# A change to a kernel

A Trainium2 kernel in Tile. Each change is traced through the code before it is run; then its result is given, and at the end why.

## The inputs

From the reference program:

~~~python
D_MODEL = 1024
BATCH = 1
SEQ = 1024
DEPTH = 1
CHUNK = 64
EPS = 1e-6
SSM_WIDTH = 512
SSM_GROUP = 16
SSM_GROUPS = SSM_WIDTH // SSM_GROUP
SSM_STATE = 64
DT_MIN = 1e-3
DT_MAX = 1e-1
ATT_HEADS = 8
HEAD_DIM = 128
ATT_WIDTH = ATT_HEADS * HEAD_DIM
Q_BLOCK = 128
N_BRANCHES = 2
IN_SPLITS = (
    SSM_WIDTH,
    SSM_WIDTH + ATT_WIDTH,
    SSM_WIDTH + 2 * ATT_WIDTH,
    SSM_WIDTH + 3 * ATT_WIDTH,
    SSM_WIDTH + 3 * ATT_WIDTH + ATT_HEADS,
    SSM_WIDTH + 3 * ATT_WIDTH + ATT_HEADS + D_MODEL,
)
IN_COLS = SSM_WIDTH + 3 * ATT_WIDTH + ATT_HEADS + N_BRANCHES * D_MODEL
PEER_HEADS = 8
PEER_KEYS = 128
PEER_EXPERTS = PEER_KEYS * PEER_KEYS
PEER_QUERY = 256
PEER_HALF = PEER_QUERY // 2
PEER_TOPK = 16
TOKEN_BLOCK = 128
kernel_name = "hybrid_s5_fox_peer_block"
~~~

The reference program's inputs, by name, type and shape:

~~~text
x: float32 [1, 1024, 1024]
mix_norm_g: float32 [1, 1024]
w_in: float32 [1, 1024, 5640]
ssm_a_re: float32 [1, 32, 64]
ssm_a_im: float32 [1, 32, 64]
ssm_log_step: float32 [1, 32]
ssm_b_re: float32 [1, 32, 64, 16]
ssm_b_im: float32 [1, 32, 64, 16]
ssm_c_re: float32 [1, 32, 16, 64]
ssm_c_im: float32 [1, 32, 16, 64]
ssm_d: float32 [1, 512]
ssm_w_glu: float32 [1, 512, 2048]
fox_forget_bias: float32 [1, 8]
q_norm_g: float32 [1, 128]
k_norm_g: float32 [1, 128]
w_out: float32 [1, 1024, 1024]
ffn_norm_g: float32 [1, 1024]
peer_w_query: float32 [1, 1024, 2048]
peer_sub_keys: float32 [1, 8, 2, 128, 128]
peer_u: float32 [1, 16384, 1024]
peer_v: float32 [1, 16384, 1024]
~~~

## The kernel

This version passes the check below. Parts that the changes do not touch are left out, as marked.

~~~python
import math
from contextlib import ExitStack, contextmanager
import concourse.bass as bass
import concourse.tile as tile
from concourse import mybir
from concourse._compat import with_exitstack
import concourse._compat as _compat
def _warn_once_fixed(msg, *args, **kwargs):
    kwargs.pop("level", None)
    pass
_compat.warn_once_per_call_stack = _warn_once_fixed
_compat.log.warn_once_per_call_stack = _warn_once_fixed
try:
    import concourse.bass as _b
    _b.log.warn_once_per_call_stack = _warn_once_fixed
except Exception:
    pass
FT = mybir.dt.float32
FR = mybir.dt.float32r
BF = mybir.dt.bfloat16
I32 = mybir.dt.int32
U32 = mybir.dt.uint32
AF = mybir.ActivationFunctionType
OP = mybir.AluOpType
AX = mybir.AxisListType.X
DVE, PE = mybir.EngineType.DVE, mybir.EngineType.PE
S = 1024
D = 1024
P = 128
GROUPS = ((0, 512), (512, 512))
DENSE = (1, 2, 3, 4, 5)
GATHERED = (0, 6, 7)
H = 8
L = 8
CH = 16
EPS = 1e-6
BESIDE = {"first": (0, 0), "att": (3, 1), "score": (0, 1), "resp": (3, 2),
          "branch": (4, 3), "glu": (1, 3), "out": (3, 4), "norm": (1, 2), "mix": (0, 0)}
SETUP, SCAN = 2, 3
PUMP_ACT, PUMP_ROW = 1.0, 5.1
BATCH = 32
NCAND = 60
PASSES = ((0, 0), (0, 1), (1, 0))
def passes(n, late=0):
    first = [z for z in PASSES if not z[late]]
    return [(k, *z) for k in range(n) for z in first] + [(k, *z) for k in range(n) for z in PASSES if z[late]]
@with_exitstack
def kernel_body(ctx: ExitStack, tc: tile.TileContext, x, w_in, w_f, w_query, w_out, w_glu,
# ... lines 49 to 51 left out
    const = ctx.enter_context(tc.tile_pool(name="const", bufs=1))
    dram = ctx.enter_context(tc.tile_pool(name="dram", bufs=1, space=bass.MemoryType.DRAM))
    psum = ctx.enter_context(tc.tile_pool(name="psum", bufs=1, space=bass.MemoryType.PSUM))
    def mm_bank(shape, dtype=FT):
        return psum.tile(shape, dtype, name="mm", bufs=2)
    def tp_bank(shape, dtype=FT):
        return psum.tile(shape, dtype, name="tp", bufs=2)
    idf = const.tile([P, P], FT)
    idb = const.tile([P, P], BF)
    later = const.tile([P, P], BF)
    with tc.tile_pool(name="setup", bufs=1) as sp:
        jp = sp.tile([P, P], I32)
        nc.gpsimd.iota(jp, pattern=[[1, P]], base=0, channel_multiplier=-1)
        nc.vector.tensor_scalar(idf, jp, 0.0, None, op0=OP.is_equal)
        nc.vector.tensor_copy(idb, idf)
        nc.vector.tensor_scalar(later, jp, 0.0, -1e30, op0=OP.is_gt, op1=OP.mult)
    none = const.tile([4, P], BF)
    nc.vector.memset(none, 0.0)
    iota = const.tile([P, P], FT)
    nc.gpsimd.iota(iota, pattern=[[1, P]], base=0, channel_multiplier=0,
                   allow_small_or_imprecise_dtypes=True)
    iotb = const.tile([P, 16], BF)
    nc.vector.tensor_copy(iotb, iota[:, :16])
    def row_bcast(pool, name, src, n, parts=P):
        t = pool.tile([parts, n], FT, name=name)
        nc.sync.dma_start(t, bass.AP(tensor=src.tensor, offset=src.offset, ap=[[0, parts], [1, n]]))
        return t
    qg = const.tile([P, 1], FT)
    kg = const.tile([P, 1], FT)
    fb = const.tile([H, 1], FT)
    def load_constants():
        for t, src in ((qg, q_g), (kg, k_g), (fb, f_bias)):
            nc.sync.dma_start(t, src)
        nc.vector.tensor_scalar(qg, qg, float(P) ** -0.5, None, op0=OP.mult)
    cum_end = const.tile([H, 1], FT)
    nc.vector.memset(cum_end, 0.0)
    s_carry = const.tile([P, 2, 16], FT)
    nc.vector.memset(s_carry, 0.0)
    d_u = dram.tile([S, 512], FT, name="d_u")
    d_ck = dram.tile([H, 4, S], FT, name="d_ck")
    d_cq = dram.tile([H, 4, S], FT, name="d_cq")
    d_k = [dram.tile([P, 2, S], FT, name=f"d_k{h}") for h in range(H)]
    d_v = [dram.tile([P, S // P, 2, P], FT, name=f"d_v{h}") for h in range(H)]
    d_m = [dram.tile([P, H, n], FT, name=f"d_m{g}") for g, (_, n) in enumerate(GROUPS)]
    d_sm = dram.tile([P, 32, 256], FT, name="d_sm")
    d_t = [dram.tile([P, H, n], FT, name=f"d_t{g}") for g, (_, n) in enumerate(GROUPS)]
    d_s2 = dram.tile([P, 4, 8, P], FT, name="d_s2")
    d_uT = [dram.tile([P, 16, 2, n // L], FT, name=f"d_uT{g}") for g, (_, n) in enumerate(GROUPS)]
    d_X = [dram.tile([P, 2, n // L, 16], FT, name=f"d_X{g}") for g, (_, n) in enumerate(GROUPS)]
    d_sw = dram.tile([P, 16, 2, P], FT, name="d_sw")
    d_sc = [dram.tile([2, P, 16, P], FT, name=f"d_sc{n}") for n in range(2)]
    d_bb = dram.tile([2, P, 16, CH], FT, name="d_bb")
    d_x = [dram.tile([P, D], FT, name=f"d_x{b}") for b in range(S // P)]
    d_h = [dram.tile([P, D], FT, name=f"d_h{b}") for b in range(S // P)]
    N1 = DENSE[0] * P
    d_hT = dram.tile([P, 8, 2, GROUPS[0][1] - N1], FT, name="d_hT")
    d_s = [dram.tile([P, 2, H, 2, 16], FT, name=f"d_s{b}") for b in range(S // P)]
    @contextmanager
    def in_order(engine):
        traced = nc.cur_bb.bb.instructions
        n = len(traced)
        yield
        traced = nc.cur_bb.bb.instructions
        behind = next((i for i in reversed(traced[:n]) if i.engine == engine), None)
        for i in traced[n:]:
            if i.engine == engine:
                if behind is not None:
                    tc.add_manual_dep(i, behind.name, mybir.DependencyInfo(
                        mybir.DependencyClass.NoSync, mybir.DependencyReason.DATA), reason="in_order")
                behind = i
    def rsqrt(pool, out_, m):
        t = pool.tile(list(m.shape), FT, name="rsq_t", bufs=2)
        nc.vector.tensor_scalar(out_.bitcast(I32), m.bitcast(I32), -0.5, 1597463007.0,
                                op0=OP.mult, op1=OP.add)
        for _ in range(3):
            nc.vector.scalar_tensor_tensor(t, out_, -0.5, out_, op0=OP.mult, op1=OP.mult)
            nc.vector.tensor_mul(t, t, m)
            nc.vector.scalar_tensor_tensor(out_, t, 1.5, out_, op0=OP.add, op1=OP.mult)
    def top16(v, best, at):
        for k in range(0, 16, 8):
            nc.vector.max(best[:, k:k + 8], v)
            nc.vector.max_index(at[:, k:k + 8], best[:, k:k + 8], v)
            if k == 0:
                nc.vector.match_replace(v, best[:, 0:8], v, -3.0e38)
    def transposed(dst, src):
        for half in range(2):
            pt = tp_bank([P, 4, P])
            for i in range(4):
                c = half * 4 + i
                nc.tensor.transpose(pt[:, i, :], src[:, c * P:(c + 1) * P], idf)
            hi = dst[:, half * 4:half * 4 + 4, 0, :]
            nc.scalar.activation(hi, pt, AF.Copy)
            nc.vector.tensor_sub(dst[:, half * 4:half * 4 + 4, 1, :], pt, hi)
    def stacked(dst, src, halves=slice(0, 2), groups=slice(0, 16)):
        for j, gh in enumerate(range(2)[halves]):
            for i in range(2):
                nc.sync.dma_start(dst[i * 64:(i + 1) * 64, j], src[i, gh * 64:(gh + 1) * 64, groups])
    def s5_setup():
        G2 = 16
        with tc.tile_pool(name="s5set", bufs=1, side="right") as sp:
            def load(name, src, shape):
                t = sp.tile(shape, FT, name=name)
                nc.sync.dma_start(t, src)
                return t
# ... lines 156 to 162 left out
            def small(name):
                return sp.tile([P, G2], FT, name=name)
            def ts(o, i, a, b=None, op0=OP.mult, op1=OP.add):
                if b is None:
                    nc.vector.tensor_scalar(o, i, a, None, op0=op0)
                else:
                    nc.vector.tensor_scalar(o, i, a, b, op0=op0, op1=op1)
            def stt(o, a, s, b, op0, op1):
                nc.vector.scalar_tensor_tensor(o, a, s, b, op0=op0, op1=op1)
            MAGIC = 12582912.0
            en, er, eq = small("en"), small("er"), small("eq")
            ei = sp.tile([P, G2], I32, name="ei")
# ... lines 175 to 230 left out
            lp = sp.tile([P, 2, 9, G2], FT, name="lp")
# ... lines 232 to 272 left out
            bbr, bbi = sp.tile(big, FT, name="bbr"), sp.tile(big, FT, name="bbi")
            tb = sp.tile(big, FT, name="tb")
# ... lines 275 to 282 left out
            def lam(part, lo, n):
                v = lp[:, part, lo:lo + n, :].rearrange("p n g -> p g n")
                return v[:, :, :, None].to_broadcast([P, G2, n, CH])
            def over(v, n):
                return v[:, :, None, :].to_broadcast([P, G2, n, CH])
            cor = sp.tile([P, G2, 9, CH], FT, name="cor")
            coi = sp.tile([P, G2, 9, CH], FT, name="coi")
            tc9 = sp.tile([P, G2, 9, CH], FT, name="tc9")
# ... lines 291 to 302 left out
            win = sp.tile([P, 2, G2, 8, CH], FT, name="win")
# ... lines 304 to 314 left out
            for g0 in range(0, G2, 2):
# ... lines 316 to 320 left out
                wt = sp.tile([P, 2, 2, P], FT, name="wt", bufs=2)
# ... lines 322 to 324 left out
            bb = sp.tile([P, 2, G2, CH], FT, name="bb")
            stacked(bb, d_bb)
            rep = sp.tile([P, 2, G2, 8, CH], FT, name="win")
            for gh in range(2):
                nc.vector.tensor_copy(rep[:, gh], over(bb[:, gh], 8))
            for g0 in range(0, 32, 4):
                gh, gg = divmod(g0, 16)
                co = sp.tile([P, 1, 4, P], FT, name="co", bufs=2)
# ... lines 333 to 337 left out
                kz = sp.tile([P, 4, 256], FT, name="kz", bufs=2)
# ... lines 339 to 348 left out
    lam_re = const.tile([P, 8, 2, 16], FT)
    lam_im = const.tile([P, 8, 2, 16], FT)
# ... lines 351 to 353 left out
    left = [0.0, 0.0]
    def pump(n, m=0):
        for i, (work, k) in enumerate(((pending, n), (gating, m))):
            left[i] += k
            while left[i] >= 1 and work:
                left[i] -= 1
                if next(work[0], True):
                    work.pop(0)
            if not work:
                left[i] = 0.0
    def front(g):
        t0, GT = GROUPS[g]
        NB, NC, B0 = GT // P, GT // L, t0 // P
        last_group = g + 1 == len(GROUPS)
        def hl_tile():
            return fe.tile([P, 8, 2, GT], FR, name="hT")
        def inverse_root(pool, o, m):
            nc.vector.tensor_scalar(m, m, 1.0 / D, EPS, op0=OP.mult, op1=OP.add)
            rsqrt(pool, o, m)
        def unit(src, part, kk=8):
            pump(*BESIDE[part])
            if g == 0 and part == "att":
                for _ in range(SETUP):
                    next(setup, None)
            parts = []
            for k0 in range(0, kk, 4):
                ws = fe.tile([P, 4, 2, 256], FR, name="ws", bufs=4)
                if g == 0:
                    raw = wp.tile([P, 4, 256], FT, name="wraw", bufs=2)
                    nc.sync.dma_start(raw, src[:, k0:k0 + 4, :])
                    nc.scalar.activation(ws[:, :, 0, :], raw, AF.Copy)
                    nc.vector.tensor_sub(ws[:, :, 1, :], raw, ws[:, :, 0, :])
                    kept = dram.tile([P, 4, 2, 256], FT, name=f"d_w{len(split)}")
                    nc.sync.dma_start(kept, ws.bitcast(FT))
                    split.append(kept)
                else:
                    nc.sync.dma_start(ws.bitcast(FT), split.pop(0))
                parts.append(ws)
            return parts
        def by_token(o, act, w, b, late=1):
            for n, (k, i, j) in enumerate(passes(8, late)):
                nc.tensor.matmul(o, act[:, k, i, b * P:(b + 1) * P], w[k // 4][:, k % 4, j, :],
                                 start=(n == 0), stop=(n == 23))
        def by_column(o, act, w, c, kk=8):
            for n, (k, i, j) in enumerate(passes(kk)):
                nc.tensor.matmul(o, w[k // 4][:, k % 4, i, c * P:(c + 1) * P], act[:, k, j, :],
                                 start=(n == 0), stop=(n == 3 * kk - 1))
        hT = hl_tile()
        with tc.tile_pool(name=f"nrm{g}", bufs=1, side="right", reuse_waits="tile") as sp:
            xs = []
            ms = sp.tile([P, NB], FT, name="ms")
            rs = sp.tile([P, NB], FT, name="rs")
            for b in range(NB):
                xb = sp.tile([P, D], FT, name="xb", bufs=NB)
                nc.sync.dma_start(xb, x[t0 + b * P:t0 + (b + 1) * P, :])
                sq = sp.tile([P, D], FT, name="sq", bufs=NB)
# ... lines 410 to 414 left out
            for b in range(NB):
                inverse_root(sp, rs[:, b:b + 1], ms[:, b:b + 1])
                hb = sp.tile([P, D], FT, name="sq", bufs=NB)
                nc.vector.scalar_tensor_tensor(hb, xs[b], rs[:, b:b + 1], gmix, op0=OP.mult, op1=OP.mult)
                transposed(hT[:, :, :, b * P:(b + 1) * P], hb)
        yield
        with tc.tile_pool(name=f"fg{g}", bufs=1, side="left", reuse_waits="tile") as sp:
            wf = sp.tile([P, 8, H], FT, name="wf")
            nc.sync.dma_start(wf, w_f)
            wfs = sp.tile([P, 8, 2, H], FR, name="wfs")
# ... lines 425 to 432 left out
            lg = sp.tile([H, GT], FT, name="lg")
            nc.vector.tensor_scalar(lg, pf, fb, None, op0=OP.add)
            ab = sp.tile([H, GT], FT, name="ab")
# ... lines 436 to 439 left out
            ones = sp.tile([H, GT], FT, name="ones")
            nc.vector.memset(ones, 1.0)
            cum = sp.tile([H, GT], FT, name="cum")
            nc.vector.tensor_tensor_scan(cum, ones, lg, cum_end, op0=OP.mult, op1=OP.add)
            nc.vector.tensor_copy(cum_end, cum[:, GT - 1:GT])
            rows = sp.tile([H, 5, GT], FR, name="rows")
# ... lines 446 to 454 left out
        with tc.tile_pool(name=f"upr{g}", bufs=1, side="right", reuse_waits="tile") as sp:
            for c in range(2):
                w = unit(w_in[c], "first")
                for b in range(NB):
                    pp = mm_bank([P, 256])
                    by_token(pp, hT, w, b)
                    ut = sp.tile([P, 256], FT, name="ut", bufs=2)
                    nc.scalar.activation(ut, pp, AF.Copy)
                    nc.sync.dma_start(d_u[t0 + b * P:t0 + (b + 1) * P, c * 256:(c + 1) * 256], ut)
        HC = 2 * NC
        def load_chunks(pool):
            uc = pool.tile([HC, L, 256], FT, name="uc")
            for e in range(2):
                nc.sync.dma_start(uc[e * NC:(e + 1) * NC], d_u[t0:t0 + GT, e * 256:(e + 1) * 256]
                                  .rearrange("(c t) n -> c t n", t=L))
            return uc
        def scan():
            with tc.tile_pool(name=f"scan{g}", bufs=1, side="right", reuse_waits="tile") as ip:
                uc = load_chunks(ip)
                up = ip.tile([HC, 16, L, CH], FT, name="up")
                uT = ip.tile([P, 16, 2, NC], FT, name="uT")
                swt = []
                for k0 in range(0, 16, 8):
                    sw = ip.tile([P, 8, 2, P], FT, name="sw", bufs=2)
                    nc.sync.dma_start(sw, d_sw[:, k0:k0 + 8])
                    swt.append(sw)
                X = ip.tile([P, 2, NC + 1, 16], FT, name="X")
                nc.vector.tensor_copy(up, uc.rearrange("c t (q h) -> c q t h", q=16))
                for q0 in range(0, 16, 4):
                    pt = tp_bank([P, 4, 2, NC])
                    for q in range(4):
                        nc.tensor.transpose(pt[:, q].rearrange("p e c -> p (e c)"),
                                            up[:, q0 + q].rearrange("c t h -> c (t h)"), idf[:HC, :HC])
                    nc.scalar.activation(uT[:, q0:q0 + 4], pt, AF.Copy)
                nc.sync.dma_start(d_uT[g], uT)
                nc.vector.tensor_copy(X[:, :, 0], s_carry)
                for g0 in range(0, 16, 2):
                    pt = psum.tile([P, 2, 2, NC], FT, name="S", bufs=2)
                    for gg in range(2):
                        e, k = divmod(g0 + gg, 8)
                        for gh in range(2):
                            for i in range(2):
                                nc.tensor.matmul(pt[gh * 64:gh * 64 + 64, gg, i, :],
                                                 swt[e][:, k, i, gh * 64:gh * 64 + 64],
                                                 uT[:, 2 * k + gh, e, :], start=True, stop=True)
                    nc.scalar.activation(X[:, :, 1:, g0:g0 + 2].rearrange("p i c g -> p g i c"), pt, AF.Copy)
                shape = [P, 8, 2, 16]
                def advance(to, re, im, state, swapped):
                    t1 = ip.tile(shape, FT, name="t1", bufs=2)
                    t2 = ip.tile(shape, FT, name="t2", bufs=2)
                    nc.vector.tensor_mul(t1, re, state)
                    nc.vector.tensor_mul(t2, im, swapped)
                    nc.vector.tensor_add(to, to, t1)
                    nc.vector.tensor_add(to, to, t2)
                one_re = lam_re[:, 0:1].to_broadcast(shape)
                one_im = lam_im[:, 0:1].to_broadcast(shape)
                runs = X[:, :, 1:].rearrange("p i (s j) g -> p s j i g", s=8)
                for j in range(1, NC // 8):
                    advance(runs[:, :, j], one_re, one_im, runs[:, :, j - 1], runs[:, :, j - 1, ::-1, :])
                for s0 in range(0, NC, 8):
                    s = X[:, :, s0:s0 + 1].rearrange("p i s g -> p s i g")
                    advance(X[:, :, s0 + 1:s0 + 9].rearrange("p i s g -> p s i g"), lam_re, lam_im,
                            s.to_broadcast(shape), s[:, :, ::-1, :].to_broadcast(shape))
                nc.vector.tensor_copy(s_carry, X[:, :, NC])
                nc.sync.dma_start(d_X[g], X[:, :, :NC])
        if g:
            scan()
            yield
        ap_ctx = ExitStack()
        sp = ap_ctx.enter_context(tc.tile_pool(name=f"att{g}", bufs=1, side="left", reuse_waits="tile"))
        pj = apart[0] if g else sp
        for hp in range(4):
# ... lines 527 to 530 left out
            raws = []
            ss = pj.tile([P, 2, NB, 2], FT, name="ss", bufs=2)
            rs = pj.tile([P, 2, NB, 2], FT, name="rs", bufs=2)
            for qk in range(2):
                w = unit(w_in[2 + 4 * qk + hp], "att")
                raw = pj.tile([P, NB, 2, P], FT, name="qkraw", bufs=2)
                for b in range(NB):
# ... lines 538 to 540 left out
                    for h in range(2):
                        sq = pj.tile([P, P], FT, name="sq")
# ... lines 543 to 547 left out
            for qk, gv in ((0, qg), (1, kg)):
                raw = raws[qk]
                nc.vector.tensor_mul(raw, raw, rs[:, qk, :, :, None].to_broadcast([P, NB, 2, P]))
                xT = sp.tile([P, 2, 2, GT], FR, name=("qT", "kT")[qk])
# ... lines 552 to 562 left out
            vs = sp.tile([P, 2, NB, 2, P], FR, name="vs")
# ... lines 564 to 568 left out
            if not last_group:
                for h in range(2):
                    nc.sync.dma_start(d_k[2 * hp + h][:, :, t0:t0 + GT], kT[:, h].bitcast(FT))
                    nc.sync.dma_start(d_v[2 * hp + h][:, B0:B0 + NB], vs[:, h].bitcast(FT))
            wg = unit(w_in[18 + hp], "att")
            for h in range(2):
                hd = 2 * hp + h
                n_keys = t0 + GT
                rk = sp.tile([4, S], FR, name="rk")
                nc.gpsimd.dma_start(rk[:, :n_keys], d_ck[hd, :, :n_keys])
                rq = sp.tile([4, GT], FR, name="rq")
                nc.gpsimd.dma_start(rq, d_cq[hd, :, t0:t0 + GT])
                keys = [(kT[:, h], t0)]
                if g:
                    kp = sp.tile([P, 2, t0], FR, name="kp")
                    nc.gpsimd.dma_start(kp, d_k[hd][:, :, :t0])
                    vp = sp.tile([P, B0, 2, P], FR, name="vp")
# ... lines 586 to 588 left out
                for b in range(NB):
                    ps = psum.tile([P, S], FT, name="S", bufs=2)
# ... lines 591 to 602 left out
                    nm = sp.tile([P, 1], FT, name="nm", bufs=4)
                    nc.vector.tensor_reduce(nm, ps[:, :n], axis=AX, op=OP.max, negate=True)
                    pr = sp.tile([P, n], FT, name=f"pr{b}")
                    sm = sp.tile([P, 1], FT, name="sm", bufs=4)
                    nc.scalar.activation(pr, ps[:, :n], AF.Exp, bias=nm, accum_out=sm)
                    ri = sp.tile([P, 1], FT, name="ri", bufs=4)
                    nc.vector.reciprocal(ri, sm)
                    nc.vector.tensor_scalar(pr, pr, ri, 2.0, op0=OP.mult, op1=OP.mult)
                    probs.append(pr)
                    pump(*BESIDE["score"])
                pa = mm_bank([P, GT])
                by_column(pa, hT, wg, h)
                ta = sp.tile([P, GT], FT, name="ta")
                nc.scalar.activation(ta, pa, AF.Tanh, scale=0.5)
                po = psum.tile([P, GT], FT, name="S", bufs=2)
                for kb in range(B0 + NB):
# ... lines 619 to 622 left out
                    pT = sp.tile([P, 2, GT], FR, name="pT", bufs=2)
# ... lines 624 to 634 left out
                nc.sync.dma_start(d_m[g][:, hd, :], ta)
        ap_ctx.close()
        ap_ctx = ExitStack()
        sp = ap_ctx.enter_context(tc.tile_pool(name=f"ssm{g}", bufs=1, side="left", reuse_waits="tile"))
        dsk = sp.tile([HC, 256], FT, name="dsk")
        for e in range(2):
            nc.sync.dma_start(dsk[e * NC:(e + 1) * NC],
                              bass.AP(tensor=d_skip.tensor, offset=d_skip.offset + e * 256, ap=[[0, NC], [1, 256]]))
        uc = load_chunks(sp)
        nc.vector.tensor_mul(uc, uc, dsk[:, None, :].to_broadcast([HC, L, 256]))
        ip_ctx = ExitStack()
        ip = ip_ctx.enter_context(tc.tile_pool(name=f"resp{g}", bufs=1, side="left", reuse_waits="tile"))
        uT = ip.tile([P, 16, 2, NC], FT, name="uT")
        nc.sync.dma_start(uT, d_uT[g])
        X = ip.tile([P, 2, NC, 16], FT, name="X")
        stacked(X, d_X[g].rearrange("p i c g -> i p c g"), groups=slice(0, NC))
        for k0 in range(0, 8, 4):
            smt = ip.tile([P, 2, 2, 4, P], FT, name="sw", bufs=3)
            nc.sync.dma_start(smt.rearrange("p a b k m -> p (a b) k m"), d_s2[:, :, k0:k0 + 4, :])
            sct = ip.tile([P, 2, 2, 4, P], FT, name="sw", bufs=3)
            for e in range(2):
                stacked(sct[:, :, e], d_sc[1], groups=slice(8 * e + k0, 8 * e + k0 + 4))
            for gh in range(2):
                pump(*BESIDE["resp"])
                pt = mm_bank([P, 4, 2, NC])
                for k in range(4):
                    for e in range(2):
                        nc.tensor.matmul(pt[:, k, e, :], smt[:, gh, e, k, :], uT[:, 2 * (k0 + k) + gh, e, :],
                                         start=True, stop=False)
                        nc.tensor.matmul(pt[:, k, e, :], sct[:, gh, e, k, :], X[:, gh, :, 8 * e + k0 + k],
                                         start=False, stop=True)
                yg = ip.tile([P, 4, HC], FT, name="yg", bufs=2)
                nc.scalar.activation(yg, pt.rearrange("p k e c -> p k (e c)"), AF.Copy)
                pb = tp_bank([HC, 4, L, CH])
                for k in range(4):
                    nc.tensor.transpose(pb[:, k].rearrange("c t h -> c (t h)"), yg[:, k, :], idf)
                dst = uc.rearrange("c t (k b h) -> c t k b h", b=2, h=CH)[:, :, k0:k0 + 4, gh, :]
                nc.vector.tensor_add(dst, dst, pb.rearrange("c k t h -> c t k h"))
        ip_ctx.close()
        ip = ap_ctx.enter_context(tc.tile_pool(name=f"glu{g}", bufs=1, side="left", reuse_waits="tile"))
        yT = ip.tile([P, 4, 2, GT], FR, name="yT")
        for cb in range(2):
            yf = ip.tile([P, 2, NC, L], FT, name="yf", bufs=2)
            for l0 in range(0, L, 4):
                pt = tp_bank([P, 4, 2, NC])
                for t in range(4):
                    nc.tensor.transpose(pt[:, t].rearrange("p e c -> p (e c)"),
                                        uc[:, l0 + t, cb * P:(cb + 1) * P], idf[:HC, :HC])
                nc.scalar.activation(yf.rearrange("p e c t -> p t e c")[:, l0:l0 + 4], pt, AF.Gelu_apprx_tanh)
            for e in range(2):
                yv = yf[:, e].rearrange("p c t -> p (c t)")
                nc.vector.tensor_copy(yT[:, 2 * e + cb, 0, :], yv)
                nc.vector.tensor_sub(yT[:, 2 * e + cb, 1, :], yv, yT[:, 2 * e + cb, 0, :])
        for q in range(4):
            w = unit(w_in[14 + q], "branch")
            pg = psum.tile([P, 2, GT], FT, name="S", bufs=2)
            for c in range(2):
                by_column(pg[:, c, :], hT, w, c)
                t = sp.tile([P, GT], FT, name="tsg", bufs=2)
                nc.scalar.activation(t, pg[:, c, :], AF.Tanh, scale=0.5)
                nc.sync.dma_start(d_t[g][:, 2 * q + c, :], t)
        mT = hl_tile()
        for q in range(4):
# ... lines 698 to 700 left out
            for c in range(2):
                pg = mm_bank([P, GT])
                by_column(pg, yT, wgate, c, 4)
                t = ip.tile([P, GT], FT, name="tg", bufs=2)
                nc.scalar.activation(t, pg, AF.Tanh, scale=0.5)
                ts = ip.tile([P, GT], FT, name="ts", bufs=2)
# ... lines 707 to 710 left out
            for c in range(2):
                mg = ip.tile([P, GT], FT, name="mg", bufs=2)
# ... lines 713 to 720 left out
        with tc.tile_pool(name=f"mix{g}", bufs=1, side="left", reuse_waits="tile") as sp:
            h2T = sp.tile([P, 8, 2, GT], FR, name="h2T")
            nx = ExitStack()
            mp = nx.enter_context(tc.tile_pool(name=f"res{g}", bufs=1, side="left", reuse_waits="tile"))
            gffn = row_bcast(mp, "gffn", g_ffn, D)
            xs = []
            for b in range(NB):
                xb = mp.tile([P, D], FT, name="xb", bufs=NB)
# ... lines 729 to 738 left out
            ms = mp.tile([P, NB], FT, name="ms")
            rs = mp.tile([P, NB], FT, name="rs")
            for b in range(NB):
                nc.sync.dma_start(d_x[B0 + b], xs[b])
                sq = mp.tile([P, D], FT, name="sq", bufs=2)
                nc.scalar.activation(sq, xs[b], AF.Square, accum_out=ms[:, b:b + 1])
            for b in range(NB):
                inverse_root(mp, rs[:, b:b + 1], ms[:, b:b + 1])
                hb = mp.tile([P, D], FT, name="sq", bufs=2)
# ... lines 748 to 756 left out
            sp = nx.enter_context(tc.tile_pool(name=f"query{g}", bufs=1, side="left", reuse_waits="tile"))
            tops = [sp.tile([P, 2, H, 2, 16], FT, name="tops", bufs=NB) for _ in range(NB)]
# ... lines 759 to 763 left out
            for h in range(H):
                w = unit(w_query[h], "mix")
                sk = sp.tile([P, 2, P], FT, name="sk", bufs=2)
                nc.sync.dma_start(sk, sub_keys[:, 2 * h:2 * h + 2, :])
                qs = []
                for c in range(2):
                    pq = mm_bank([P, GT])
                    by_column(pq, h2T, w, c)
                    q = sp.tile([P, GT], FT, name="q", bufs=2)
                    nc.scalar.activation(q, pq, AF.Copy)
                    qs.append(q)
                for b in range(0, NB, 2):
# ... lines 776 to 780 left out
                    sc = sp.tile([P, 2, 2, P], FT, name="sc", bufs=2)
# ... lines 782 to 789 left out
    SEGS = ((0, 1, 0, 16), (1, 2, 16, 8), (3, 5, 32, 4), (8, 8, 52, 1))
    def select(b, gathers):
        top = ep.tile([P, 2, H, 2, 16], FT, name="top")
        nc.sync.dma_start(top, d_s[b])
        sv, si = top[:, 0], top[:, 1].bitcast(U32)
        sf = ep.tile([P, H, 2, 16], BF, name="sf")
        nc.vector.tensor_copy(sf, si)
        cs = ep.tile([P, H, NCAND], FT, name="cs")
# ... lines 798 to 802 left out
        bs = ep.tile([P, H, 16], FT, name="bs")
        pi = ep.tile([P, P], U32, name="pi")
        for h in range(H):
            top16(cs[:, h, :], bs[:, h, :], pi[:, h * 16:(h + 1) * 16])
        ps = ep.tile([P, 2, P], U32, name="ps")
        ab = ep.tile([P, 2, P], FT, name="ab")
        q = ep.tile([P, 2, P], FT, name="pq")
# ... lines 810 to 822 left out
        ah = ep.tile([P, 2, P], BF, name="ps")
        nc.vector.tensor_copy(ah, ab)
        e = ep.tile([P, 2, P], FT, name="pq")
        for c in range(2):
            for h0 in range(0, H, 4):
                hs = slice(h0, h0 + 4)
                shape = [P, 4, 16, 16]
                eq = ep.tile(shape, BF, name="top")
# ... lines 831 to 835 left out
        if gathers:
            gt = ep.tile([P, H, 16], FT, name="gt", bufs=2)
        else:
            gt = ep.tile([P, H, 16], FT, name="cs")
        nc.vector.tensor_sub(gt, bs, bs[:, :, 0:1].to_broadcast([P, H, 16]))
        nc.scalar.activation(gt, gt, AF.Exp)
        z = ep.tile([P, H], FT, name="z")
# ... lines 843 to 848 left out
        if gathers:
            idx = ep.tile([P, P], I32, name="idx", bufs=2)
# ... lines 851 to 854 left out
    def turned(e, gt, pool):
        pt = tp_bank([P, 3, P])
        for i, v in enumerate((e[:, 0], e[:, 1], gt)):
            nc.tensor.transpose(pt[:, i, :], v, idf)
        eT = pool.tile([P, 3, P], FT, name="eT", bufs=1)
        nc.scalar.activation(eT, pt, AF.Copy)
        return eT
    def experts(b, idx, gt):
        h2 = gp.tile([P, D], FT, name="h2")
        nc.sync.dma_start(h2, d_h[b])
        acc = gp.tile([P, D], FT, name="acc")
        nc.sync.dma_start(acc, d_x[b])
        dots = gp.tile([P, P], FT, name="dots")
# ... lines 868 to 873 left out
        def fetch(table, k):
            r = rows[table, k] = row_tile()
            at = idx[:, k:k + 1]
            if table:
                if k % BATCH == 0:
                    second[0] = gp.tile([P, BATCH], I32, name="second", bufs=2)
                    nc.vector.tensor_scalar(second[0], idx[:, k:k + BATCH], 1.0, None, op0=OP.add)
                at = second[0][:, k % BATCH:k % BATCH + 1]
            nc.gpsimd.indirect_dma_start(out=r, out_offset=None, in_=halves,
                                         in_offset=bass.IndirectOffsetOnAxis(ap=at, axis=0))
        def use(table, k):
# ... lines 885 to 890 left out
            if (k + 1) % BATCH == 0:
                of = slice(k + 1 - BATCH, k + 1)
                dt = dots[:, of]
                t = gp.tile([P, BATCH], FT, name="t")
# ... lines 895 to 911 left out
    def gathered():
        for i, b in enumerate(GATHERED):
            if i and i + 1 < len(GATHERED):
                chosen.append(select(GATHERED[i + 1], True))
            yield from experts(b, *chosen[i])
    row_pools = []
    row_at = [0]
    def row_tile():
        n = sum(m for _, m in row_pools)
        i = row_at[0] % n
        row_at[0] += 1
        for p, m in row_pools:
            if i < m:
                return p.tile([P, D], FT, name="r", bufs=m)
            i -= m
    ND = len(DENSE)
    TD = ND * P
    TH = TD // 2
    CF = 2
    C4 = 4
    C8 = 8
    TG = 16
    TS = 4
    LAG = 16
    AHEAD = tuple(r for r in range(P) if r % 4 == 3)
    d_g = [dram.tile([n, P, TD // TG, C4, TG], FT, name=f"d_g{i}") for i, n in enumerate((CF, P // C4 - CF))]
    d_a = dram.tile([len(AHEAD), P, TD], FT, name="d_a")
    dense_ctx, gates_ctx = ExitStack(), ExitStack()
    dense_hT = []
    def gates(b, sp, bufs, found, then):
# ... lines 942 to 945 left out
        def marks(t1):
            shape = [P, TS, P]
            one = sp.tile(shape, FT, name="one", bufs=3)
            two = sp.tile(shape, FT, name="two", bufs=3)
            for i, v in enumerate((one, two)):
                nc.vector.tensor_tensor(v, iota[:, None, :].to_broadcast(shape),
                                        eT[:, i, t1:t1 + TS, None].to_broadcast(shape), op=OP.is_equal)
            for t in range(TS):
                nc.scalar.activation(two[:, t, :], two[:, t, :], AF.Copy, scale=eT[:, 2, t1 + t:t1 + t + 1])
            made.append((one, two))
        marks(0)
        marks(TS)
        for t0 in range(0, P, TG):
            sg = sp.tile([P, P // C4, C4, TG], FT, name="sg", bufs=bufs)
# ... lines 960 to 975 left out
    def first_gates():
        sp = gates_ctx.enter_context(tc.tile_pool(name="gates0", bufs=1, side="right"))
        blocks = [b for b in DENSE if b * P < GROUPS[0][1]]
        found = select(blocks[0], False)
        for _ in range(LAG):
            yield
        for b in blocks[1:]:
            found = yield from gates(b - 1, sp, 2, found, lambda: select(b, False))
        yield from gates(blocks[-1], sp, 2, found, lambda: None)
    def dense_input(h2T):
        dp = dense_ctx.enter_context(tc.tile_pool(name="dhT", bufs=1, side="right"))
        hT = dp.tile([P, 8, 2, TD], FR, name="dhT")
        n0 = GROUPS[0][1] - N1
        nc.gpsimd.dma_start(hT[:, :, :, :n0], d_hT)
        for k in range(8):
            nc.gpsimd.dma_start(hT[:, k, :, n0:], h2T[:, k, :, :TD - n0])
        dense_hT.append(hT)
    def dense():
        hT = dense_hT[0]
        dctx = dense_ctx
        row_pools.append((dctx.enter_context(tc.tile_pool(name="rows1", bufs=1, side="right")), 2))
        dn = dctx.enter_context(tc.tile_pool(name="dense", bufs=1, side="left", reuse_waits="tile"))
        def act(r):
            parts = []
            for k0 in range(0, 8, 4):
                raw = dn.tile([P, 4, P], FT, name="uraw", bufs=3)
                nc.sync.dma_start(raw, ut[r, :, k0:k0 + 4, :])
                us = dn.tile([P, 4, 2, P], FR, name="us", bufs=3)
# ... lines 1004 to 1006 left out
            ag = dn.tile([P, TD], FT, name="ag", bufs=3)
# ... lines 1008 to 1016 left out
        vp = dctx.enter_context(tc.tile_pool(name="values", bufs=1, side="left", reuse_waits="tile"))
        early = [vp.tile([P, 2, TD], FR, name="w", bufs=C8) for _ in range(1)]
        def last_gates(sp):
            found = select(last_blocks[0], False)
            for _ in range(LAG):
                yield
            for b in last_blocks[1:]:
                found = yield from gates(b - 1, sp, 2, found, lambda: select(b, False))
            yield from gates(last_blocks[-1], sp, 2, found, lambda: chosen.append(select(GATHERED[1], True)))
        with tc.tile_pool(name="gates", bufs=1, side="left", reuse_waits="tile") as sp:
# ... lines 1027 to 1032 left out
        op = dctx.enter_context(tc.tile_pool(name="output", bufs=1, side="left", reuse_waits="tile"))
        acc = op.tile([P, ND, D], FT, name="acc")
        for r0 in range(0, P, C8):
            ws = []
            for r in range(r0, r0 + C8):
                pump(PUMP_ROW)
                if r % C4 == 0:
                    gs = op.tile([P, TD // TG, C4, TG], FT, name="gs", bufs=2)
                    nc.sync.dma_start(gs, d_g[r // C4 >= CF][r // C4 % CF if r // C4 < CF else r // C4 - CF])
                if r in AHEAD:
                    ag = dn.tile([P, TD], FT, name="ag", bufs=3)
# ... lines 1044 to 1046 left out
                w = early.pop() if early else vp.tile([P, 2, TD], FR, name="w", bufs=C8)
# ... lines 1048 to 1052 left out
            for dh in range(2):
                pv = [psum.tile([P, 2, 512], FT, name="S", bufs=2) for _ in range(ND // 2)]
# ... lines 1055 to 1057 left out
                for i, w in enumerate(ws):
                    r = r0 + i
                    raw = vp.tile([P, 512], FT, name="vraw", bufs=2)
                    c0 = D + dh * 512
                    nc.sync.dma_start(raw, uv[r * P:(r + 1) * P, c0:c0 + 512])
                    vs = vp.tile([P, 2, 512], FR, name="vs", bufs=2)
# ... lines 1064 to 1084 left out
    fe = fe_ctx.enter_context(tc.tile_pool(name="fe", bufs=1, side="left", reuse_waits="tile"))
    wp_ctx = ExitStack()
    wp = wp_ctx.enter_context(tc.tile_pool(name="wraw", bufs=1, side="right"))
# ... lines 1088 to 1096 left out
    ep = ctx.enter_context(tc.tile_pool(name="ep", bufs=1, side="right"))
    gp = ctx.enter_context(tc.tile_pool(name="gp", bufs=1, side="right"))
    row_pools.append((gp, 4))
    apart.append(apart_ctx.enter_context(tc.tile_pool(name="apart", bufs=1, side="right")))
# ... lines 1101 to 1107 left out
_OUT = ((1, 1024, 1024), "float32")
# ... lines 1109 to 1112 left out
    def units(w, k):
        return c(w.reshape(k, 128, -1, 256).transpose(2, 1, 0, 3))
    w = a["w_in"]
    wi = np.concatenate([w[:, :3584], w[:, 3592:]], axis=1)
    def states(v):
        return c(v.reshape(16, 2, 64, -1).transpose(1, 2, 0, 3).reshape(128, 16, -1))
# ... lines 1119 to 1142 left out
def kernel(**inputs):
# ... lines 1144 to 1150 left out
    for name, a in _layout(inputs).items():
        arrays[f"in_{name}_dram"] = a
        args.append(nc.dram_tensor(f"in_{name}_dram", a.shape, _mybir.dt.from_np(a.dtype),
# ... lines 1154 to 1156 left out
    o = nc.dram_tensor("out_0_dram", shape, dt, kind="ExternalOutput").ap()
# ... lines 1158 to 1163 left out
~~~

## The check

Each version is built for the chip and then run in the instruction-level simulator with its race detector on. The run must end, and the outputs must be finite and agree with the reference within bounds. A version can fail by a data race, a semaphore race, a deadlock, NaN or inf, wrong values, a read of memory that it has not written, or a refusal by the build. The simulator fills memory that was never written with NaN and refuses most reads of bytes that still belong to an earlier tile. Tile gives a tile its slot at its first write; tiles of one tag take their slots in the order in which the code first writes them, while other ready work may be reordered; a deadlock over slots is found when the kernel is built. The race detector takes semaphore waits and drains, with what follows from them, as order. Queue order serves between TensorE's matmuls and transposes, except in the row-tile case below; on another engine it does not order a compute instruction's write after an earlier compute instruction's read, whatever the distance. It also counts as data races, when nothing orders them, two engines on one PSUM bank and 32-partition quadrant, reads included; two matmuls from different row tiles of one tiling mode into one bank and quadrant; and two Pool instructions in which different Q7 cores both read or both write the same 16 partitions, the cores being counted from each operand's start partition. A wait on an engine's compute instruction covers its earlier compute instructions. Most reads of SBUF or PSUM bytes last written under another tensor's name are refused, padding included.

## Change 1, to the kernel above

~~~diff
--- before.py
+++ after.py
@@ -35,7 +35,7 @@
 CH = 16
 EPS = 1e-6
 BESIDE = {"first": (0, 0), "att": (3, 1), "score": (0, 1), "resp": (3, 2),
-          "branch": (4, 3), "glu": (1, 3), "out": (3, 4), "norm": (1, 2), "mix": (0, 0)}
+          "branch": (4, 3), "glu": (1, 4), "out": (4, 4), "norm": (1, 2), "mix": (0, 0)}
 SETUP, SCAN = 2, 3
 PUMP_ACT, PUMP_ROW = 1.0, 5.1
 BATCH = 32
@@ -97,6 +97,7 @@
     d_t = [dram.tile([P, H, n], FT, name=f"d_t{g}") for g, (_, n) in enumerate(GROUPS)]
     d_s2 = dram.tile([P, 4, 8, P], FT, name="d_s2")
     d_uT = [dram.tile([P, 16, 2, n // L], FT, name=f"d_uT{g}") for g, (_, n) in enumerate(GROUPS)]
+    d_yT = [dram.tile([P, 4, 2, n], FT, name=f"d_yT{g}") for g, (_, n) in enumerate(GROUPS)]
     d_X = [dram.tile([P, 2, n // L, 16], FT, name=f"d_X{g}") for g, (_, n) in enumerate(GROUPS)]
     d_sw = dram.tile([P, 16, 2, P], FT, name="d_sw")
     d_sc = [dram.tile([2, P, 16, P], FT, name=f"d_sc{n}") for n in range(2)]
@@ -413,7 +414,8 @@
             if g == 0:
                 load_constants()
             for b in range(NB):
-                inverse_root(sp, rs[:, b:b + 1], ms[:, b:b + 1])
+                if b % 2 == 0:
+                    inverse_root(sp, rs[:, b:b + 2], ms[:, b:b + 2])
                 hb = sp.tile([P, D], FT, name="sq", bufs=NB)
                 nc.vector.scalar_tensor_tensor(hb, xs[b], rs[:, b:b + 1], gmix, op0=OP.mult, op1=OP.mult)
                 transposed(hT[:, :, :, b * P:(b + 1) * P], hb)
@@ -517,8 +519,63 @@
                             s.to_broadcast(shape), s[:, :, ::-1, :].to_broadcast(shape))
                 nc.vector.tensor_copy(s_carry, X[:, :, NC])
                 nc.sync.dma_start(d_X[g], X[:, :, :NC])
+        def response():
+            ap_ctx = ExitStack()
+            sp = ap_ctx.enter_context(tc.tile_pool(name=f"ssm{g}", bufs=1, side="right", reuse_waits="tile"))
+            dsk = sp.tile([HC, 256], FT, name="dsk")
+            for e in range(2):
+                nc.sync.dma_start(dsk[e * NC:(e + 1) * NC],
+                                  bass.AP(tensor=d_skip.tensor, offset=d_skip.offset + e * 256, ap=[[0, NC], [1, 256]]))
+            uc = load_chunks(sp)
+            nc.vector.tensor_mul(uc, uc, dsk[:, None, :].to_broadcast([HC, L, 256]))
+            ip_ctx = ExitStack()
+            ip = ip_ctx.enter_context(tc.tile_pool(name=f"resp{g}", bufs=1, side="right", reuse_waits="tile"))
+            uT = ip.tile([P, 16, 2, NC], FT, name="uT")
+            nc.sync.dma_start(uT, d_uT[g])
+            X = ip.tile([P, 2, NC, 16], FT, name="X")
+            stacked(X, d_X[g].rearrange("p i c g -> i p c g"), groups=slice(0, NC))
+            for k0 in range(0, 8, 4):
+                smt = ip.tile([P, 2, 2, 4, P], FT, name="sw", bufs=3)
+                nc.sync.dma_start(smt.rearrange("p a b k m -> p (a b) k m"), d_s2[:, :, k0:k0 + 4, :])
+                sct = ip.tile([P, 2, 2, 4, P], FT, name="sw", bufs=3)
+                for e in range(2):
+                    stacked(sct[:, :, e], d_sc[1], groups=slice(8 * e + k0, 8 * e + k0 + 4))
+                for gh in range(2):
+                    pump(*BESIDE["resp"])
+                    pt = mm_bank([P, 4, 2, NC])
+                    for k in range(4):
+                        for e in range(2):
+                            nc.tensor.matmul(pt[:, k, e, :], smt[:, gh, e, k, :], uT[:, 2 * (k0 + k) + gh, e, :],
+                                             start=True, stop=False)
+                            nc.tensor.matmul(pt[:, k, e, :], sct[:, gh, e, k, :], X[:, gh, :, 8 * e + k0 + k],
+                                             start=False, stop=True)
+                    yg = ip.tile([P, 4, HC], FT, name="yg", bufs=2)
+                    nc.scalar.activation(yg, pt.rearrange("p k e c -> p k (e c)"), AF.Copy)
+                    pb = tp_bank([HC, 4, L, CH])
+                    for k in range(4):
+                        nc.tensor.transpose(pb[:, k].rearrange("c t h -> c (t h)"), yg[:, k, :], idf)
+                    dst = uc.rearrange("c t (k b h) -> c t k b h", b=2, h=CH)[:, :, k0:k0 + 4, gh, :]
+                    nc.vector.tensor_add(dst, dst, pb.rearrange("c k t h -> c t k h"))
+            ip_ctx.close()
+            ip = ap_ctx.enter_context(tc.tile_pool(name=f"act{g}", bufs=1, side="right", reuse_waits="tile"))
+            yT = ip.tile([P, 4, 2, GT], FR, name="yT")
+            for cb in range(2):
+                yf = ip.tile([P, 2, NC, L], FT, name="yf", bufs=2)
+                for l0 in range(0, L, 4):
+                    pt = tp_bank([P, 4, 2, NC])
+                    for t in range(4):
+                        nc.tensor.transpose(pt[:, t].rearrange("p e c -> p (e c)"),
+                                            uc[:, l0 + t, cb * P:(cb + 1) * P], idf[:HC, :HC])
+                    nc.scalar.activation(yf.rearrange("p e c t -> p t e c")[:, l0:l0 + 4], pt, AF.Gelu_apprx_tanh)
+                for e in range(2):
+                    yv = yf[:, e].rearrange("p c t -> p (c t)")
+                    nc.vector.tensor_copy(yT[:, 2 * e + cb, 0, :], yv)
+                    nc.vector.tensor_sub(yT[:, 2 * e + cb, 1, :], yv, yT[:, 2 * e + cb, 0, :])
+            nc.sync.dma_start(d_yT[g], yT.bitcast(FT))
+            ap_ctx.close()
         if g:
             scan()
+            response()
             yield
         ap_ctx = ExitStack()
         sp = ap_ctx.enter_context(tc.tile_pool(name=f"att{g}", bufs=1, side="left", reuse_waits="tile"))
@@ -528,6 +585,8 @@
                 for _ in setup:
                     pass
                 scan()
+            if g == 0 and hp == SCAN + 1:
+                response()
             raws = []
             ss = pj.tile([P, 2, NB, 2], FT, name="ss", bufs=2)
             rs = pj.tile([P, 2, NB, 2], FT, name="rs", bufs=2)
@@ -610,10 +669,23 @@
                     nc.vector.tensor_scalar(pr, pr, ri, 2.0, op0=OP.mult, op1=OP.mult)
                     probs.append(pr)
                     pump(*BESIDE["score"])
-                pa = mm_bank([P, GT])
-                by_column(pa, hT, wg, h)
-                ta = sp.tile([P, GT], FT, name="ta")
-                nc.scalar.activation(ta, pa, AF.Tanh, scale=0.5)
+                if h == 0:
+                    tas = []
+                    for hh in range(2):
+                        pa = mm_bank([P, GT])
+                        by_column(pa, hT, wg, hh)
+                        ta = sp.tile([P, GT], FT, name="ta", bufs=2)
+                        nc.scalar.activation(ta, pa, AF.Tanh, scale=0.5)
+                        tas.append(ta)
+                else:
+                    w = unit(w_in[14 + hp], "branch")
+                    for c in range(2):
+                        pa = mm_bank([P, GT])
+                        by_column(pa, hT, w, c)
+                        t = sp.tile([P, GT], FT, name="tsg")
+                        nc.scalar.activation(t, pa, AF.Tanh, scale=0.5)
+                        nc.sync.dma_start(d_t[g][:, 2 * hp + c, :], t)
+                ta = tas[h]
                 po = psum.tile([P, GT], FT, name="S", bufs=2)
                 for kb in range(B0 + NB):
                     b0 = max(0, kb - B0)
@@ -635,64 +707,9 @@
                 nc.sync.dma_start(d_m[g][:, hd, :], ta)
         ap_ctx.close()
         ap_ctx = ExitStack()
-        sp = ap_ctx.enter_context(tc.tile_pool(name=f"ssm{g}", bufs=1, side="left", reuse_waits="tile"))
-        dsk = sp.tile([HC, 256], FT, name="dsk")
-        for e in range(2):
-            nc.sync.dma_start(dsk[e * NC:(e + 1) * NC],
-                              bass.AP(tensor=d_skip.tensor, offset=d_skip.offset + e * 256, ap=[[0, NC], [1, 256]]))
-        uc = load_chunks(sp)
-        nc.vector.tensor_mul(uc, uc, dsk[:, None, :].to_broadcast([HC, L, 256]))
-        ip_ctx = ExitStack()
-        ip = ip_ctx.enter_context(tc.tile_pool(name=f"resp{g}", bufs=1, side="left", reuse_waits="tile"))
-        uT = ip.tile([P, 16, 2, NC], FT, name="uT")
-        nc.sync.dma_start(uT, d_uT[g])
-        X = ip.tile([P, 2, NC, 16], FT, name="X")
-        stacked(X, d_X[g].rearrange("p i c g -> i p c g"), groups=slice(0, NC))
-        for k0 in range(0, 8, 4):
-            smt = ip.tile([P, 2, 2, 4, P], FT, name="sw", bufs=3)
-            nc.sync.dma_start(smt.rearrange("p a b k m -> p (a b) k m"), d_s2[:, :, k0:k0 + 4, :])
-            sct = ip.tile([P, 2, 2, 4, P], FT, name="sw", bufs=3)
-            for e in range(2):
-                stacked(sct[:, :, e], d_sc[1], groups=slice(8 * e + k0, 8 * e + k0 + 4))
-            for gh in range(2):
-                pump(*BESIDE["resp"])
-                pt = mm_bank([P, 4, 2, NC])
-                for k in range(4):
-                    for e in range(2):
-                        nc.tensor.matmul(pt[:, k, e, :], smt[:, gh, e, k, :], uT[:, 2 * (k0 + k) + gh, e, :],
-                                         start=True, stop=False)
-                        nc.tensor.matmul(pt[:, k, e, :], sct[:, gh, e, k, :], X[:, gh, :, 8 * e + k0 + k],
-                                         start=False, stop=True)
-                yg = ip.tile([P, 4, HC], FT, name="yg", bufs=2)
-                nc.scalar.activation(yg, pt.rearrange("p k e c -> p k (e c)"), AF.Copy)
-                pb = tp_bank([HC, 4, L, CH])
-                for k in range(4):
-                    nc.tensor.transpose(pb[:, k].rearrange("c t h -> c (t h)"), yg[:, k, :], idf)
-                dst = uc.rearrange("c t (k b h) -> c t k b h", b=2, h=CH)[:, :, k0:k0 + 4, gh, :]
-                nc.vector.tensor_add(dst, dst, pb.rearrange("c k t h -> c t k h"))
-        ip_ctx.close()
         ip = ap_ctx.enter_context(tc.tile_pool(name=f"glu{g}", bufs=1, side="left", reuse_waits="tile"))
         yT = ip.tile([P, 4, 2, GT], FR, name="yT")
-        for cb in range(2):
-            yf = ip.tile([P, 2, NC, L], FT, name="yf", bufs=2)
-            for l0 in range(0, L, 4):
-                pt = tp_bank([P, 4, 2, NC])
-                for t in range(4):
-                    nc.tensor.transpose(pt[:, t].rearrange("p e c -> p (e c)"),
-                                        uc[:, l0 + t, cb * P:(cb + 1) * P], idf[:HC, :HC])
-                nc.scalar.activation(yf.rearrange("p e c t -> p t e c")[:, l0:l0 + 4], pt, AF.Gelu_apprx_tanh)
-            for e in range(2):
-                yv = yf[:, e].rearrange("p c t -> p (c t)")
-                nc.vector.tensor_copy(yT[:, 2 * e + cb, 0, :], yv)
-                nc.vector.tensor_sub(yT[:, 2 * e + cb, 1, :], yv, yT[:, 2 * e + cb, 0, :])
-        for q in range(4):
-            w = unit(w_in[14 + q], "branch")
-            pg = psum.tile([P, 2, GT], FT, name="S", bufs=2)
-            for c in range(2):
-                by_column(pg[:, c, :], hT, w, c)
-                t = sp.tile([P, GT], FT, name="tsg", bufs=2)
-                nc.scalar.activation(t, pg[:, c, :], AF.Tanh, scale=0.5)
-                nc.sync.dma_start(d_t[g][:, 2 * q + c, :], t)
+        nc.sync.dma_start(yT.bitcast(FT), d_yT[g])
         mT = hl_tile()
         for q in range(4):
             wgate = unit(w_glu[4 + q], "glu", 4)
@@ -743,7 +760,8 @@
                 sq = mp.tile([P, D], FT, name="sq", bufs=2)
                 nc.scalar.activation(sq, xs[b], AF.Square, accum_out=ms[:, b:b + 1])
             for b in range(NB):
-                inverse_root(mp, rs[:, b:b + 1], ms[:, b:b + 1])
+                if b % 2 == 0:
+                    inverse_root(mp, rs[:, b:b + 2], ms[:, b:b + 2])
                 hb = mp.tile([P, D], FT, name="sq", bufs=2)
                 nc.vector.scalar_tensor_tensor(hb, xs[b], rs[:, b:b + 1], gffn, op0=OP.mult, op1=OP.mult)
                 nc.sync.dma_start(d_h[B0 + b], hb)
~~~

### Trace

1. The hunks, in order.
 - `BESIDE`: "glu" becomes (1, 4) and "out" (4, 4). `SETUP, SCAN = 2, 3` stays as context.
 - `d_yT`: two new DRAM tiles [128, 4, 2, 512] FT, one per group.
 - First norm: `inverse_root` on two columns of `ms`/`rs` when `b % 2 == 0`.
 - New `response()`: the skip, response and gelu code, now in pools `ssm{g}`, `resp{g}`, `act{g}` on the right side. It uses tags mm and tp and ends with a DMA to `d_yT[g]`.
 - `if g: scan(); response(); yield`.
 - In the `hp` loop: `if g == 0 and hp == SCAN + 1: response()`.
 - Attention: both `ta` tiles at h == 0 (`bufs=2`), and a "branch" unit at h == 1 using mm banks and `tsg`.
 - The old ssm/gelu/branch block is removed; `yT` is loaded from `d_yT[g]`.
 - Second norm: the same pairing as the first.

2. Pump numbers. The pairs only say how many generator steps to trace beside a unit. `pump` stops when a list is empty (`if not work: left[i] = 0.0`). The lines that fill `pending` and `gating` and drain them at the end are left out, so no shortage can be read from the printed code. Nothing here touches memory by itself.

3. Paired norm: is `ms[:, b + 1]` written when `inverse_root` reads `ms[:, b:b + 2]`? NB = 512 // 128 = 4, so the calls are at b = 0 (columns 0, 1) and b = 2 (columns 2, 3), and none reaches past column 3. In the second norm an earlier loop over all b writes `accum_out=ms[:, b:b + 1]`, so all four columns precede the call. In the first norm the writer of `ms` lies in left-out lines 410 to 414, while the tile is [P, 4] and the compute loop is a separate later one. `rsqrt` allocates `t` from `list(m.shape)`, hence [128, 2], matching its operands. `rs[:, b:b + 1]` for odd b was produced one trip earlier. The pairing holds.

4. Attention, weights. Unit order decides `split`, which is pushed for g = 0 and popped from the front for g = 1. Does moving "branch" upset it? Both groups run the same loop: `w_in[18 + hp]` as `wg`, then `w_in[14 + hp]` at h == 1. `response()` contains no `unit`, so pushes and pops stay in step. `ws` has four slots and a unit takes two (`kk=8`). At h == 0 `wg` serves both `hh`, so by the branch unit at h == 1 its last readers are already traced, and Tile supplies the slot waits. The indices 14 to 17 cover all four old q values.

5. Attention, outputs. `tas` holds two tiles in two slots of "ta". Head h uses `tas[h]`, and `nc.sync.dma_start(d_m[g][:, hd, :], ta)` sends each out. The next hp's first `ta` takes the slot of the previous head 0, whose readers are all earlier in the code. `tsg` has one slot: the c = 1 write waits for the c = 0 DMA, which depends on nothing later. `d_t[g][:, 2 * hp + c]` covers columns 0 to 7 over the loop. The mm tile [128, 512] FT is 2 KiB, one bank, and tags mm 2, tp 2, S 2 × 2 banks make eight. No cycle appears.

6. `response()` inner code. For g = 1 it follows `scan()`, which wrote `d_uT[1]` and `d_X[1]` by DMA; Tile tracks the DRAM tiles. The right side holds dsk 1 KiB, uc 8, uT 8, X 8, sw 3 × 8, yg 2 × 2 = 53 KiB, close to scan's own set (uc 8, up 8, uT 8, sw 16, X about 8, t1/t2 about 4), so growth is small. The final DMA fills all of `d_yT[1]` from a `yT` whose eight [128, 512] slices are written by `tensor_copy` and `tensor_sub`. Group 1's load therefore has a writer.

7. Who writes `d_yT[0]`? For g = 0 the branch `if g:` is skipped, so the only remaining call is
 `if g == 0 and hp == SCAN + 1: response()`
 inside `for hp in range(4):`. With `SCAN = 3` the test is hp == 4. Trips by hand: hp = 0, 0 == 4 false; hp = 1, false; hp = 2, false; hp = 3, 3 == 4 false; the loop ends. Could SCAN be smaller? The first hunk shows `SETUP, SCAN = 2, 3` unchanged. Could the call sit outside the loop? Its indentation matches `raws = []` in the loop body, and `ap_ctx.close()` after the loop is followed directly by the glu pool. So `response()` is never traced for group 0.

8. Consequence. After the loop, `nc.sync.dma_start(yT.bitcast(FT), d_yT[g])` with g = 0 reads `d_yT[0]`, 128 × 4096 floats. The only writer in the diff is `nc.sync.dma_start(d_yT[g], yT.bitcast(FT))` inside `response()`, and the removed block, which computed `yT` on chip, is gone. The name `d_yT0` is new, so no older line writes it. The DMA is the first access to that tile, on every schedule. If it were let through, the fill is NaN, and `by_column(pg, yT, wgate, c, 4)` would carry it into group 0's outputs; the refused read comes earlier.

9. Remaining place: whether `pump` inside `response()` for g = 1 opens a right-side pool such as `gates0` in between. The driver lines that fill the lists are left out, so this stays open. It would be met, if at all, in group 1.

10. Weighing. The norms, the unit order, the `ta` slots and group 1's `d_yT` are closed by the lines quoted. The missing call for group 0 is certain: hp stops at 3 and the test asks for 4. The forecast is a failure by reading `d_yT[0]`, memory never written, with NaN in the output only as the second-ranked form of the same fault.

Verdict before the run: it reads memory that it has not written, or goes out of bounds (chance of passing: 3 in 100).

### Result

The version produced NaN or inf.

~~~text
NonfiniteError: d_yT0_115 has 524288 nan elements, 100%
~~~

## Trying a fix

Step 7 found it: `d_yT0_115` is `d_yT[0]`, and its 524288 NaN elements are all 128 × 4 × 2 × 512. A repair must trace `response()` for group 0 after its `scan()`; testing `hp == SCAN` does so without moving the scan or the setup.

~~~diff
--- before.py
+++ after.py
@@ -586,5 +586,5 @@
                     pass
                 scan()
-            if g == 0 and hp == SCAN + 1:
+            if g == 0 and hp == SCAN:
                 response()
             raws = []
~~~

At hp = 3 `response()` now follows `scan()`, so `d_uT[0]`, `d_X[0]` and then `d_yT[0]` have writers before their loads. The new risk is space on the right side: about 53 KiB beside the attention pool, against about 52 for the scan, and the setup's larger tiles likely fitted there earlier. Group 0's pump lists are likely empty, so no pool should open in between. Group 1's space and pool order remain the smaller doubt. Chance of passing: 86 in 100.

The patched version passed the check.

The pass confirms the repair: group 0's response is now computed before the gate loads it. The patched version was not run on a chip. The patch cures the fault and adds no needless order. That `scan()` sits under `hp == SCAN`, and that group 0's pump lists are empty, rested on left-out lines. The patch gives up the attention trip that `SCAN + 1` asks for between scan and response. Calling `response()` after the loop would also give `d_yT[0]` a writer before its load, but that was not tried.

## Why change 1 failed

The deciding rule comes from the code, the loop bound, and from the check's NaN fill of memory never written. Before the change group 0 built `yT` on chip after the loop, under no test of `hp`, so `yT` needed no DRAM tile. The fault would remain on a chip (not run): the gate would use whatever those DRAM bytes held.

The trace in hindsight. Step 7 decided it, and step 8's read of the unwritten `d_yT[0]` holds.

Imprecise in step 8: "the refused read comes earlier". The message reports NaN elements, in `d_yT0` itself: the run stopped at that read, but reported it as NaN and not as a read of memory that it has not written. Step 10 repeats it, putting NaN "only as the second-ranked form of the same fault"; NaN was what was reported, in `d_yT0` and not in an output.

False in step 7: the close is "followed directly by the glu pool"; `ap_ctx = ExitStack()` stands between. The conclusion is unaffected.

Step 9's doubt, resting on left-out driver lines, is settled for the check: the patched version keeps group 1's call and passes. Steps 2 and 3 also leaned on left-out lines, so step 10 says too much when it calls the norms "closed by the lines quoted": the writer of `ms` in the first norm is not printed. The patched version passes with both edits, though no run tested either alone. No second fault was established.

To carry over. When work moves into a function called under a loop-index test, evaluate the test with the printed constant for the indices that the loop takes, for each group, and check that a writer of each new tile is really traced before the tile is read.
